# A change to a kernel

A Trainium2 kernel in raw Bass. Each change is traced through the code before it is run; then its result is given, and at the end why.

## The inputs

From the reference program:

~~~python
D_MODEL = 1024
BATCH = 1
SEQ = 256
DEPTH = 2
D_FF = 2816
NORM_EPS = 1e-6
NSA_HEADS = 8
NSA_KV_HEADS = 2
NSA_GROUP = NSA_HEADS // NSA_KV_HEADS
NSA_HEAD_DIM = 64
CMP_BLOCK = 32
CMP_STRIDE = 16
SEL_BLOCK = 64
SEL_TOPK = 16
WINDOW = 512
Q_BLOCK = 128
ROPE_THETA = 10000.0
FORCE_SCORE = 1e4
SSD_HEADS = 16
SSD_HEAD_DIM = 64
SSD_D_INNER = SSD_HEADS * SSD_HEAD_DIM
SSD_GROUPS = 2
SSD_STATE = 128
SSD_CONV = 4
SSD_CHUNK = 128
SSD_NORM_EPS = 1e-5
RWKV_HEAD_DIM = 64
RWKV_HEADS = D_MODEL // RWKV_HEAD_DIM
DECAY_LORA = 64
AAA_LORA = 64
GATE_LORA = 160
RWKV_GN_EPS = 64e-5
N_EVEN = (DEPTH + 1) // 2
N_ODD = DEPTH // 2
NSA_Q_W = NSA_HEADS * NSA_HEAD_DIM
NSA_KV_W = NSA_KV_HEADS * NSA_HEAD_DIM
SSD_XBC = SSD_D_INNER + 2 * SSD_GROUPS * SSD_STATE
IN_SPLITS = (NSA_Q_W, NSA_KV_W, NSA_KV_W, NSA_KV_W, NSA_KV_W, NSA_KV_W, NSA_KV_W,
             NSA_HEADS * 3, SSD_D_INNER, SSD_XBC, SSD_HEADS)
IN_WIDTH = sum(IN_SPLITS)
MIX_OUT_WIDTH = NSA_Q_W + SSD_D_INNER
def setup_inputs(seed=0):
    out = dict(first_inputs(seed))
    for name, value in second_inputs(seed + 1).items():
        if name != "x":
            out[name + "_2"] = value
    return out
def setup_inputs(seed=0):
    import zlib
    import numpy as np
    out = dict(_drawn_inputs(seed))
    spreads = {}
    factors = {'a_cmp_pe_k': 64.0,
     'a_cmp_pe_v': 8.0,
     'c_w1': 8.0,
     'c_w2': 8.0,
     'c_ln_b': 4.487,
     'gdn_norm_w_2': 64.0,
     'moe_group_b_2': 25.653,
     'moe_expert_b_2': 30.569}
    for name, (base, spread) in spreads.items():
        noise = np.random.default_rng([zlib.crc32(name.encode()), seed]).standard_normal(out[name].shape)
        drawn = base * np.exp(spread * noise) if base else spread * noise
        out[name] = __import__('jax').numpy.asarray(drawn.astype(out[name].dtype))
    for name, factor in factors.items():
        out[name] = (out[name] * factor).astype(out[name].dtype)
    return out
~~~

## The kernel

This version passes the check below. Parts that the changes do not touch are left out, as marked.

~~~python
from contextlib import ExitStack
import numpy as np
import concourse.bass as bass
import concourse.mybir as mybir
from concourse.alu_op_type import AluOpType as ALU
F32 = mybir.dt.float32
F32R = mybir.dt.float32r
ACT = mybir.ActivationFunctionType
AX = mybir.AxisListType.X
P = 128
D = 1024
T = 256
# ... lines 13 to 20 left out
FFN_BLOCKS = 2816 // FB
# ... lines 22 to 26 left out
class Pack:
    def __init__(self):
        self.at, self.parts, self.n, self.first = {}, [], 0, 0
    def add(self, name, a):
        a = np.asarray(a)
        full = np.zeros((P, a.shape[1]), np.float32)
        full[:a.shape[0]] = a
        self.at[name] = (self.n, a.shape[1])
        self.parts.append(full)
        self.n += a.shape[1]
    def features(self, name, a):
        self.add(name, np.asarray(a).reshape(-1, P).T)
    def rows(self, name, a):
# ... lines 40 to 51 left out
def shape_constants(pk, gains):
# ... lines 53 to 58 left out
    pk.first = pk.n
    pk.add("ones", np.ones((P, P), np.float32))
    pk.add("half_ones", (s // 64 == t // 64).astype(np.float32))
    pk.add("upto", (s <= t).astype(np.float32))
    pk.add("before", (s < t).astype(np.float32))
    u, v = s % 64, t[:, 0:64]
    pk.add("chunk_ident", (u == v).astype(np.float32))
    pk.add("chunk_upto", (u <= v).astype(np.float32))
# ... lines 67 to 74 stand in the diff
    pk.add("sin", np.sin(ang).astype(np.float32).T[np.arange(P) % 32])
    turn = np.zeros((P, P), np.float32)
    for m in range(P):
# ... lines 78 to 94 left out
    pk, slots = Pack(), []
# ... lines 96 to 199 left out
class Signals:
    def __init__(self, nc, ctx):
        self.nc, self.ctx = nc, ctx
        self.raised, self.engine_of, self.used_in = [], {}, {}
        self.sems, self.counts, self.values = {}, {}, {}
        self.engine, self.stage, self.real = None, "", False
# ... lines 206 to 227 left out
    def up(self, name, *key):
        if not self.real:
            assert self.engine_of.setdefault(name, self.engine) == self.engine, name
            self.used_in.setdefault(name, set()).add(self.stage)
            self.raised.append((name, key))
            return None, 1
        return self.sems[name], 1
    def ge(self, name, *key):
        if not self.real:
            return None, 0
        return self.sems[name], self.values[name, key]
# ... lines 239 to 249 left out
class Banks:
    def __init__(self, k):
        self.k, self.turn, self.place, self.until = k, 0, {}, {}
    def restart(self):
        self.turn, self.until = 0, {}
    def take(self, e, key, *used_up, of=(4, 5, 6, 7)):
        b = of[self.turn % len(of)]
        self.turn += 1
        for signal in self.until.get(b, ()):
            e.wait_ge(*self.k.ge(*signal))
        self.until[b] = used_up
        self.place[key] = b
        return self.k.bank[b]
    def at(self, *key):
        return self.k.bank[self.place.get(key, 0)]
class Weights:
    def __init__(self, k, n_slots):
        self.k, self.n_slots = k, n_slots
        self.loaded = [0] * (RING + MOE_EXTRA)
        self.order, self.where = [], {}
        self.to_load = self.to_use = self.extra_end = 0
# ... lines 271 to 282 left out
    def take(self):
        self.to_use += 1
        return self.to_use - 1
# ... lines 286 to 289 left out
    def done(self, i, *signals):
        loc, mem, _ = self.where[i]
        self.load(loc, mem, *signals)
class Kernel:
    def __init__(self, nc, x_in, w_in, pack_in, out, n_slots, at, first):
        self.nc, self.x_in, self.w_in, self.pack_in, self.out, self.params_at = nc, x_in, w_in, pack_in, out, at
# ... lines 296 to 299 left out
        self.up, self.ge = self.signals.up, self.signals.ge
# ... lines 301 to 303 left out
        sb = lambda n, s, t=F32: c.enter_context(nc.sbuf_tensor(n, s, t))
        self.ring = sb("weight_ring", [P, RING, SLOT])
        self.pk = sb("params_sb", [P, pack_in.shape[1]])
# ... lines 307 to 321 left out
        self.banks = Banks(self)
# ... lines 323 to 326 left out
    def par(self, name, lo=0, n=None, rows=P):
        o, w = self.params_at[name]
        return self.pk[0:rows, o + lo:o + (w if n is None else lo + n)]
# ... lines 330 to 335 stand in the diff
        for i, loc, mem, conditions in self.weights.order:
            if i == 3:
                e.dma_start(self.pk[:, self.first:], self.pack_in[:, self.first:]).then_inc(self.params_in, 16)
            for stage in self.stages:
                if stage.sync_at == i:
                    stage.sync(e)
# ... lines 342 to 344 left out
        for stage in self.stages:
            if stage.sync_at == self.weights.n_slots:
                stage.sync(e)
        last = self.stages[-1].n
        for q in range(TT):
            for f in range(2):
                e.wait_ge(*self.ge("x_new", last, q, f))
# ... lines 352 to 354 left out
        for stage in self.stages:
# ... lines 356 to 362 left out
        for stage in self.in_order():
# ... lines 364 to 367 left out
        for stage in self.in_order():
# ... lines 369 to 372 left out
        for stage in self.in_order():
# ... lines 374 to 377 left out
        for stage in self.in_order():
# ... lines 379 to 394 left out
        on = {"PE": block.tensor, "DVE": block.vector, "ACT": block.scalar, "POOL": block.gpsimd, "SP": block.sync}
# ... lines 396 to 400 left out
def halves(ps, m=2):
# ... lines 402 to 406 left out
class Stage:
    sync_at = -1
    def __init__(self, k):
        self.k, self.n = k, len(k.stages)
        self.mem, self.on_pool = ExitStack(), set()
        self.gain_row = k.h_tok[:, 1, :]
        self.setup()
        self.mem.close()
        k.stages.append(self)
    def sb(self, name, shape, dtype=F32, stack=None):
        return (stack or self.mem).enter_context(self.k.nc.sbuf_tensor(f"{name}_{self.n}", shape, dtype))
# ... lines 418 to 492 left out
        ps = k.banks.take(e, (self.n, key), ("deviation", self.n, key))
# ... lines 494 to 612 left out
        for _ in range(n_slots):
# ... lines 614 to 624 left out
    def split_act(self, e, u):
        k = self.k
        i, src, w, before = self.units[u]
# ... lines 628 to 631 left out
    def split_lo(self, e, u):
        k = self.k
        i, src, w, before = self.units[u]
# ... lines 635 to 672 left out
    def columns_pe(self, e, u, ps, tag=None):
# ... lines 674 to 703 left out
class Ffn(Stage):
    DEEP = 3
    def __init__(self, k, g_in):
        self.g_in = g_in
        super().__init__(k)
# ... lines 709 to 793 left out
    def act(self, e):
# ... lines 795 to 797 left out
        for b in range(FFN_BLOCKS):
# ... lines 799 to 805 left out
            before, behind = self.around_turn(b)
# ... lines 807 to 828 left out
    def dve(self, e):
# ... lines 830 to 834 left out
        for b in range(FFN_BLOCKS):
# ... lines 836 to 841 left out
            before, behind = self.around_turn(b)
            last = b == FFN_BLOCKS - 1
# ... lines 844 to 851 left out
    def pool(self, e):
        self.back_pool(e)
# ... lines 854 to 873 left out
        ps = [self.gate_up_bank(e, 0, q) for q in range(TT)]
# ... lines 875 to 893 left out
        ps = k.banks.take(e, (n, "hidden_T", b), ("hidden_lo", n, b), of=(7,))
# ... lines 895 to 912 left out
        def one(bank, fc, part, w_part, stop=False):
# ... lines 914 to 927 left out
    def pe(self, e):
        k, n = self.k, self.n
        self.begin(e)
        self.turn_in_pe(e, k.x, lambda q, f: (self.x_key(q, f),) if n else (), lambda c: (("source_lo", n, 0, c),))
        self.first_gate_up_pe(e)
        for b in range(FFN_BLOCKS):
            if b + 1 < FFN_BLOCKS:
                self.gate_up_pe(e, b + 1, 0)
            else:
                self.down_pe(e, b - 1)
            self.turn_pe(e, b)
            if b + 1 < FFN_BLOCKS:
                self.gate_up_pe(e, b + 1, 1)
                if b + 2 < FFN_BLOCKS:
                    self.down_pe(e, b)
        self.last_down_pe(e)
# ... lines 944 to 956 left out
    def pe(self, e):
        k, n = self.k, self.n
        self.begin(e)
        self.norm_pe(e)
        self.x_r = self.x_r_in
        for u in range(24):
            part = u % 6 // 2
            empty = (("conv_b", n, u), ("conv_gate", n, u), ("conv_u", n, u))[part]
            ps = k.banks.take(e, (n, "unit", u), empty)
            self.columns_pe(e, u, ps[:, 0:T], "h" if u == 0 else None)
        self.spread_pe(e, k.gain[:, 0, 1, :])
        self.x_r = self.x_r_out
        self.out_rows_pe(e, 24, "out")
# ... lines 970 to 1034 left out
    def pool(self, e):
        k, n, K = self.k, self.n, self.TAPS
        e.memset(self.u_T[:, :, 0:K - 1], 0.0).then_inc(*k.up("conv_zeros", n))
        for c in range(C):
            e.wait_ge(*k.ge("conv_taps", n, c, K - 1))
            e.wait_ge(*k.ge("conv_b", n, 6 * (c // 2) + c % 2))
            e.tensor_tensor(self.out[:, c, :], self.taps[:, c % 2, :], self.b_T[:, c, :], ALU.mult).then_inc(*k.up("conv_out", n, c))
        self.back_pool(e)
class Moe(Stage):
    PAIRS = N_EXP // 2
    def __init__(self, k, layer):
        self.i = layer
        super().__init__(k)
    def setup(self):
        k, sb = self.k, self.sb
# ... lines 1050 to 1063 left out
        inner = ExitStack()
# ... lines 1065 to 1104 left out
        ps = k.banks.take(e, (n, "logits_T"), ("logits_T", n), of=(3,))
# ... lines 1106 to 1115 left out
        ps = k.banks.take(e, (n, "logits"), ("logits_biased", n), of=(1,))
# ... lines 1117 to 1147 left out
    def router_dve(self, e):
# ... lines 1149 to 1157 left out
        tmp, grp, tmp2, els, e1, e2, rest, both = (s[:, :, 8 * j:8 * j + 8] for j in range(1, 9))
        ps = k.banks.at(n, "logits")[:, 0:T].rearrange("p (q f) -> p q f", q=TT)
# ... lines 1160 to 1210 left out
        (i_g, w_g), (i_u, w_u), _ = self.shared_slots[u // 2]
        ps = k.banks.take(e, (n, "shared", u), ("shared_hidden", n, u, 0), of=(4 + u % 3,))
# ... lines 1213 to 1245 left out
        ps = k.banks.take(e, (n, "ranks"), ("over_capacity", n), of=(7,))
# ... lines 1247 to 1254 left out
        ps = k.banks.at(n, "ranks")
# ... lines 1256 to 1300 left out
        ps = k.banks.take(e, (n, "gather", g, m), ("packed_h", n, g, m))
# ... lines 1302 to 1319 left out
        ps = k.banks.take(e, (n, "packed", p), ("packed_hidden", n, p))
# ... lines 1321 to 1345 left out
        ps = k.banks.take(e, (n, "turned", p), ("turned", n, p), ("place_gates", n, p), ("scatter", n, p))
# ... lines 1347 to 1355 left out
        ps = k.banks.at(n, "turned", p)
# ... lines 1357 to 1371 left out
        ps = k.banks.take(e, (n, "down", p, m), ("expert_lo", n, p, m))
# ... lines 1373 to 1396 left out
    def scatter_pe(self, e, p):
# ... lines 1398 to 1400 left out
        last = p == self.PAIRS - 1
# ... lines 1402 to 1412 left out
    def experts_pe(self, e):
        for p in range(self.PAIRS):
            if p == self.PAIRS - 1:
                over = self.overflow_load(e)
            g, before, behind = self.gathers_in(p)
# ... lines 1418 to 1429 left out
    def experts_act(self, e):
        for m in range(4):
            self.gather_act(e, 0, m)
        for p in range(self.PAIRS):
            if p == self.PAIRS - 1:
                over = self.overflow_load(e)
            g, before, behind = self.gathers_in(p)
# ... lines 1437 to 1505 left out
    def overflow_act(self, e, over):
        k, late = self.k, self.late_name
        with self.overflow_begin(e, over):
            self.overflow_wait(e)
            for x in range(N_EXP):
# ... lines 1511 to 1513 left out
                e.activation(self.gate_sb[:, :], k.bank[6][:, 0:T], ACT.Copy).then_inc(*k.up(late("rows"), x))
# ... lines 1515 to 1518 left out
    def overflow_dve(self, e, over):
        k, late = self.k, self.late_name
        with self.overflow_begin(e, over):
# ... lines 1522 to 1529 left out
            for x in range(N_EXP):
                for fc in range(2):
# ... lines 1532 to 1535 left out
                    e.wait_ge(*k.ge(late("rows"), x))
# ... lines 1537 to 1539 left out
    def pe(self, e):
        self.begin(e)
        self.norm_pe(e)
        self.logits_pe(e)
        self.shared_pe(e, 0)
        self.logits_turn_pe(e)
        self.tokens_pe(e)
        self.shared_pe(e, 1)
        self.shared_pe(e, 2)
        self.shared_down_pe(e, 0)
        self.ranks_pe(e)
        self.shared_pe(e, 3)
        self.spread_pe(e, self.k.gain[:, self.i, 3, :])
        for m in range(4):
            self.gather_pe(e, 0, m)
            if m < 3:
                self.shared_down_pe(e, m + 1)
        over = self.experts_pe(e)
        self.overflow_pe(e, over)
    def act(self, e):
        k, n = self.k, self.n
        self.norm_act(e, k.gain[:, self.i, 2, :], k.mod[self.i][:, 3 * C:4 * C])
        self.gate_row_act(e)
        self.tokens_act(e)
        self.shared_act(e, 0)
        self.router_act(e)
        for u in range(1, 4):
            self.shared_act(e, u)
        self.spread_act(e)
        over = self.experts_act(e)
        self.overflow_act(e, over)
        self.back_act(e)
    def dve(self, e):
        k = self.k
        self.norm_dve(e, k.gain[:, self.i, 2, :], k.mod[self.i][:, 3 * C:4 * C])
        self.logits_dve(e)
        self.router_dve(e)
        self.tokens_dve(e)
        for u in range(3):
            self.shared_dve(e, u)
        self.ranks_dve(e)
        self.select_dve(e, 0)
        self.shared_dve(e, 3)
        over = self.experts_dve(e)
        self.overflow_dve(e, over)
        self.back_dve(e, lambda f: k.ge("gain_row", self.n, f))
    def pool(self, e):
        self.back_pool(e)
def four(m):
# ... lines 1589 to 1680 stand in the diff
    return mask.unsqueeze(1).to_broadcast([P, m, 64])
class ChunkInverse:
    def __init__(self, stage, levels, side):
        self.stage, self.k, self.levels, self.side = stage, stage.k, levels, side
        self.steps = 1 + 2 * (len(levels) - 1)
    def at(self, buf, nt, tag, nt_signal, free):
        self.buf, self.nt, self.tag, self.nt_signal, self.free = buf, nt, tag, nt_signal, free
        return self
    def key(self, *what):
        return (self.stage.n, self.tag, self.side, *what)
    def product(self, e, ps, lo, left, right):
        for m in range(4):
            for i in range(2):
                rows = slice(64 * i, 64 * i + 64)
                mm = e.matmul(ps[rows, lo + 64 * m:lo + 64 * m + 64], left(rows, m), right(rows, m), start=True, stop=True)
        return mm
    def pe(self, e, s):
        k, b = self.k, self.buf
        tt, t = (lambda rows, m: b["T"][rows, 0, m, :]), (lambda rows, m: b["T"][rows, 1, m, :])
        x, nl = (lambda rows, m: b["x"][rows, m, :]), (lambda rows, m: b["nl"][rows, m, :])
        if s == 0:
            ps = k.banks.take(e, self.key("t"), ("inv_t", *self.key(0)))
            e.wait_ge(*k.ge("inv_start", *self.key(1)))
            self.product(e, ps, 0, tt, lambda rows, m: k.pk_rows("ident", rows)).then_inc(*k.up("inv_turned", *self.key()))
            return
        l, last = (s + 1) // 2, (s + 1) // 2 == len(self.levels) - 1
        if s % 2:
            ps = k.banks.take(e, self.key("x", l), ("inv_x", *self.key(l)))
            e.wait_ge(*k.ge("inv_nl", *self.key(l)))
            if l == 1:
                e.wait_ge(*k.ge("inv_t", *self.key(0)))
            else:
                e.wait_ge(*k.ge("inv_sum", *self.key(l - 1)))
            self.product(e, ps, 0, nl, t).then_inc(*k.up("inv_nl_t", *self.key(l)))
            return
        ps = k.banks.take(e, self.key("xt", l), ("inv_sum", *self.key(l)))
        e.wait_ge(*k.ge("inv_x", *self.key(l)))
        mm = self.product(e, ps, 0, x, tt)
        if not last:
            mm = self.product(e, ps, 256, tt, x)
        mm.then_inc(*k.up("inv_products", *self.key(l)))
    def act(self, e, s):
        k, b = self.k, self.buf
        if s == 0:
            e.wait_ge(*k.ge("inv_turned", *self.key()))
            e.activation(b["T"][:, 1, :, :], chunked(k.banks.at(*self.key("t"))), ACT.Copy).then_inc(*k.up("inv_t", *self.key(0)))
        elif s % 2:
            l = (s + 1) // 2
            if l > 1:
                e.wait_ge(*k.ge("inv_products", *self.key(l - 1)))
            e.wait_ge(*k.ge("inv_nl_t", *self.key(l)))
            e.activation(b["x"][:, :, :], chunked(k.banks.at(*self.key("x", l))), ACT.Copy).then_inc(*k.up("inv_x", *self.key(l)))
    def dve(self, e, s):
        k, b = self.k, self.buf
        if s == 0:
            e.wait_ge(*k.ge(*self.nt_signal))
            if self.free is not None:
                e.wait_ge(*k.ge(*self.free))
            e.tensor_tensor(b["nl"][:, :, :], self.nt, each(k.par("chunk_level1")), ALU.mult).then_inc(*k.up("inv_start", *self.key(0)))
            e.wait_ge(*k.ge("inv_start", *self.key(0)))
            e.tensor_tensor(b["T"][:, 0, :, :], each(k.par("chunk_ident")), b["nl"][:, :, :], ALU.add).then_inc(*k.up("inv_start", *self.key(1)))
        elif s % 2 == 0:
            l, last = (s + 1) // 2, (s + 1) // 2 == len(self.levels) - 1
            e.wait_ge(*k.ge("inv_products", *self.key(l)))
# ... lines 1745 to 1748 left out
            e.tensor_tensor(T_[:, 0:m, :], T_[:, 0:m, :], chunked(k.banks.at(*self.key("xt", l)), 0, m), ALU.add).then_inc(*k.up("inv_sum", *self.key(l)))
    def pool(self, e, s):
        k, b = self.k, self.buf
        if s % 2 == 0:
            l = s // 2 + 1
            if l >= len(self.levels):
                return
            if l == 1:
                e.wait_ge(*k.ge("inv_start", *self.key(1)))
            else:
                e.wait_ge(*k.ge("inv_nl_t", *self.key(l - 1)))
            e.tensor_tensor(b["nl"][:, :, :], self.nt, each(k.par(f"chunk_level{self.levels[l]}")), ALU.mult).then_inc(*k.up("inv_nl", *self.key(l)))
    def done(self):
        return ("inv_sum", *self.key(len(self.levels) - 1))
class Modulation:
    GROUPS, LAYER = 12, 6
    def __init__(self, k):
        self.k, self.slots, self.written = k, [], {}
# ... lines 1767 to 1775 left out
    def fill(self, e, engine, steps):
        done = self.written.get(engine, 0)
# ... lines 1778 to 1830 left out
class Rwkv(Stage):
    KAPPA = float(np.exp(-0.5))
    LEVELS = (1, 2, 4, 8, 16, 32)
    def setup(self):
        k, sb, w = self.k, self.sb, self.k.weights
# ... lines 1836 to 1843 left out
        inner = ExitStack()
# ... lines 1845 to 1848 left out
        self.product_buffers(inner, depth=3)
# ... lines 1850 to 1857 left out
        for _ in range(2):
# ... lines 1859 to 1861 left out
        inner = ExitStack()
        self.nak, self.rbk, self.tok, self.lv, self.bufs = ([{}, {}] for _ in range(5))
# ... lines 1864 to 1875 left out
        for par in range(2):
# ... lines 1877 to 1880 left out
        for par in range(2):
            self.bufs[par]["T"] = chunk_sb(f"T{par}", 2)
        self.W, self.U = chunk_sb("W", 2), chunk_sb("U", 2)
        self.S, self.Stmp = [isb(f"state{i}", [P, 4, 64]) for i in range(2)], isb("state_sum", [P, 4, 64])
        self.R_kept = isb("R_kept", [P, 4, P])
        inner.close()
        self.inverses = [ChunkInverse(self, self.LEVELS, par) for par in range(2)]
# ... lines 1888 to 1929 left out
        ps = k.banks.take(e, (n, "unit", u), ("rkv", n, u))
# ... lines 1931 to 1964 left out
        for it in range(4):
# ... lines 1966 to 1971 left out
        ps = k.banks.take(e, (n, "mean", p), ("y_less_mean", n, p))
# ... lines 1973 to 1976 left out
        ps = k.banks.take(e, (n, "var", p), ("y_log", n, p))
# ... lines 1978 to 1982 left out
        ps = k.banks.take(e, (n, "gate", m), ("gate_weighed", n, m, 1))
# ... lines 1984 to 1991 left out
        ps = halves(k.banks.at(n, "gate", m))
# ... lines 1993 to 2129 left out
    def act(self, e):
        k, n = self.k, self.n
        al = lambda x: x[:, :, :]
        kk, inv, gs = self.m1, self.xx, self.sg
# ... lines 2134 to 2179 left out
        for it in range(4):
# ... lines 2181 to 2193 left out
    def dve(self, e):
        k, n = self.k, self.n
        h, al = k.h, lambda x: x[:, :, :]
        kk, inv, gs, growth, decay, factor = self.m1, self.xx, self.sg, k.h, k.y, self.m0
# ... lines 2198 to 2221 left out
            e.tensor_scalar(inv[:, 2 * m:2 * m + 2, :], halves(k.banks.at(n, "kk", m)), 1e-24, None, ALU.max).then_inc(*k.up("kk_sums", n, "kk", m))
# ... lines 2223 to 2231 left out
                e.scalar_tensor_tensor(out=al(kk), in0=al(kk), scalar=256.0, in1=al(inv), op0=ALU.mult, op1=ALU.mult).then_inc(*k.up("kk", n))
# ... lines 2233 to 2266 left out
        for it in range(4):
# ... lines 2268 to 2278 left out
    def pool(self, e):
        k, n = self.k, self.n
        e.wait_ge(*k.ge("bonus", n, "bonus", 3))
        e.wait_ge(*k.ge("R", n))
        e.tensor_copy(self.R_kept[:, :, :], self.r[:, 4:8, P:T]).then_inc(*k.up("R_kept", n))
        for it in range(4):
            inv = [self.begin_inverse(par, it) for par in range(2)]
            for s in range(inv[0].steps):
                for v in inv:
                    v.pool(e, s)
        self.back_pool(e)
# ... lines 2290 to 2294 left out
    def cut(self, it, i=None):
# ... lines 2296 to 2302 left out
    def ready_pe(self, e, it, piece):
# ... lines 2304 to 2310 left out
        elif piece == "lv":
# ... lines 2312 to 2315 left out
            for par in range(2):
                for m in range(4):
                    for i in range(2):
                        rows, x = slice(64 * i, 64 * i + 64), 4 * par + m
# ... lines 2320 to 2342 left out
        for name, mask in self.MASKED:
# ... lines 2344 to 2349 left out
    def block_pe(self, e, it):
# ... lines 2351 to 2361 left out
        for i in range(2):
            j, rows = 2 * q + i, feat[i]
# ... lines 2364 to 2417 left out
    def block_act(self, e, it):
# ... lines 2419 to 2430 left out
        for i in range(2):
            rows = slice(64 * i, 64 * i + 64)
# ... lines 2433 to 2449 left out
    def block_dve(self, e, it):
# ... lines 2451 to 2457 left out
        for i in range(2):
            j, rows = 2 * q + i, slice(64 * i, 64 * i + 64)
# ... lines 2460 to 2478 left out
                    e.tensor_tensor(out, self.Stmp[:, :, :], decay, ALU.mult).then_inc(*k.up("state", n, sg, j + 1))
                else:
                    e.tensor_tensor(out, ps, decay, ALU.mult).then_inc(*k.up("state", n, sg, j + 1))
# ... lines 2482 to 2495 left out
class NsaSsd(Stage):
# ... lines 2497 to 2546 left out
        sb = self.sb
        self.dA, self.acs, self.dt_tmp = sb("dA", [P, TT, H]), sb("a_cumsum", [P, TT, H]), sb("dt_tmp", [P, TT, H])
        self.rate, self.dec = sb("a_rate", [P, H]), sb("decay_to_end", [P, H])
        self.xd, self.state = sb("x_dt", [P, TT, D]), sb("state_T", [P, 2, 512])
# ... lines 2551 to 2584 left out
        ps = k.banks.take(e, (n, "rotate", u), ("rope_sin", n, u))
# ... lines 2586 to 2819 left out
    def pair_dve(self, e, q, j, step):
# ... lines 2821 to 2823 left out
        if step == 0:
            mask = k.par(f"causal{q}", 0, nk).unsqueeze(1).to_broadcast([P, 2, nk])
# ... lines 2826 to 2831 left out
            e.tensor_reduce(s[:, 0:4], pb, AX, ALU.max).then_inc(*k.up("probs_max", n, q, j, 0))
            e.wait_ge(*k.ge("probs_max", n, q, j, 0))
            e.tensor_scalar(s[:, 0:4], s[:, 0:4], -self.SCALE, None, ALU.mult).then_inc(*k.up("probs_max", n, q, j, 1))
# ... lines 2835 to 2872 left out
        ps = k.banks.take(e, (n, "cumsum"), ("decay_less", n))
# ... lines 2874 to 2883 left out
        ps = k.banks.take(e, (n, "B_tok"), ("B_tok", n))
# ... lines 2885 to 3013 left out
        ps = k.banks.at(n, "cumsum")
# ... lines 3015 to 3042 left out
    def ssd_pool(self, e):
        k, n = self.k, self.n
        for x in range(4, 8):
# ... lines 3046 to 3048 left out
            e.tensor_tensor(self.grow[:, s, :, :], self.grow[:, s, :, :], four(self.xbc[:, 10 + g, P:2 * P]), ALU.mult).then_inc(*k.up("C_grown", n, x))
    def pe(self, e):
        k, n = self.k, self.n
        self.begin(e)
        self.norm_pe(e)
        self.x_r = self.x_r_in
        self.inputs_pe(e)
        self.attention_pe(e)
        self.ssd_pe(e)
        self.x_r = self.x_r_out
        e.wait_ge(*k.ge("attention_out", n, TT - 1))
        e.wait_ge(*k.ge("mod_row", 8))
        e.wait_ge(*k.ge("mod_added", 7))
        self.out_rows_pe(e, self.out0, "mix", 12)
# ... lines 3063 to 3104 left out
    def pool(self, e):
        self.inputs_pool(e)
        self.ssd_pool(e)
# ... lines 3108 to 3116 stand in the diff
        self.q_T, self.k_T, self.v_T, self.z = (sb(m, [P, C, T]) for m in ("q_T", "k_T", "v_T", "z"))
        self.ba = sb("beta_decay", [P, TT, 16])
        self.g_tmp, self.rate = sb("g_tmp", [P, TT, self.H]), sb("g_rate", [P, self.H])
        self.g_sums, self.kdec = sb("g_cumsum", [P, TT, self.H]), sb("decay_to_end", [P, self.H])
        self.units = []
        inner = ExitStack()
        self.raw, self.taps = self.sb("qkv_raw", [P, 2, K - 1 + T], F32, inner), self.sb("qkv_taps", [P, 2, T], F32, inner)
        self.product_buffers(inner)
        self.x_r_in = self.x_r
        self.plan_units(12, column_half, 1)
        self.plan_units(4, column_half)
        inner.close()
# ... lines 3129 to 3140 stand in the diff
        self.plan_units(4, row_half)
    def conv_of(self, u):
        return u if u < 16 else 16 + (u - 16) // 2 if u % 2 == 0 else None
    def unit_used(self, u):
        return ("z", self.n, (u - 17) // 2) if self.conv_of(u) is None else ("conv_raw", self.n, self.conv_of(u))
# ... lines 3146 to 3163 left out
        ps = k.banks.take(e, (n, "ba", q), ("decay_biased", n, q))
# ... lines 3165 to 3177 left out
        ps = k.banks.take(e, (n, "cumsum"), ("decay_less", n))
# ... lines 3179 to 3238 left out
        k, n, two = self.k, self.n, slice(2 * m, 2 * m + 2)
# ... lines 3240 to 3262 left out
        k, n, two = self.k, self.n, slice(2 * m, 2 * m + 2)
# ... lines 3264 to 3306 left out
        v, ps = self.ba[:, :, 8:16], k.banks.at(n, "ba", q)
# ... lines 3308 to 3326 left out
    def cumsum_dve(self, e):
        k, n = self.k, self.n
        ps = k.banks.at(n, "cumsum")
# ... lines 3330 to 3332 left out
        e.tensor_tensor(self.kdec[:, :], ps[:, 16:24], self.g_sums[:, 0, :], ALU.subtract).then_inc(*k.up("decay_less", n))
    def scaled_dve(self, e, i):
        k, n = self.k, self.n
        x, m = divmod(i, 4)
        dst, two = (self.q_T, self.k_T)[x], slice(2 * m, 2 * m + 2)
# ... lines 3338 to 3345 stand in the diff
        for s in range(3, 16):
            yield from ((0, hg, s) for hg in range(2))
            if s in (5, 7, 9):
                yield from ((1, hg, (s - 5) // 2) for hg in range(2))
        yield from ((0, hg, 16) for hg in range(2))
        for hg in range(2):
            yield 0, hg, 17
            yield 1, hg, 3
        for s in range(4, 18):
# ... lines 3355 to 3360 stand in the diff
        k, n, b = self.k, self.n, self.bufs[hg]
        h0, tq, key = 4 * hg, slice(q * P, (q + 1) * P), (self.n, q, hg)
# ... lines 3363 to 3384 left out
        elif s == 2:
# ... lines 3386 to 3388 left out
            for m in range(4):
                mm = e.transpose(ps[:, m * P:(m + 1) * P], self.v_T[:, h0 + m, tq], k.par("ident"))
            mm.then_inc(*k.up("v_turned", *key))
            if q == 0:
                ps = k.banks.take(e, ("k_tok", *key), ("k_tok", *key))
# ... lines 3394 to 3414 stand in the diff
            e.wait_ge(*k.ge("U_ready", *key))
            e.wait_ge(*k.ge("attn", *key))
            for m in range(4):
                o = ps[:, m * P:(m + 1) * P]
                if q:
                    e.matmul(o, b["state"][:, m, :], b["qd"][:, m, :], start=True, stop=False)
                mm = e.matmul(o, U[:, m, :], b[f"attn{q}"][:, m, :], start=not q, stop=True)
            mm.then_inc(*k.up("o_product", *key))
            if q == 0:
                ps = k.banks.take(e, ("S", *key), ("state_kept", n, 0, hg))
                e.wait_ge(*k.ge("k_tok", *key))
# ... lines 3426 to 3433 left out
    def block_act(self, e, hg, q, s):
        k, n, b, key = self.k, self.n, self.bufs[hg], (self.n, q, hg)
        dec = self.decays_buf(hg, q)[:, :, :]
        if s == 0:
            e.wait_ge(*k.ge("dec_capped", *key))
# ... lines 3439 to 3449 stand in the diff
            e.activation(b["state"][:, :, :], heads4(k.banks.at("S", *key)), ACT.Copy).then_inc(*k.up("state_kept", n, 0, hg))
        if q and hg:
# ... lines 3452 to 3466 left out
            elif s == 15:
                for x in range(2):
                    e.wait_ge(*k.ge("inv_products", n, 1, x, len(self.LEVELS) - 1))
# ... lines 3470 to 3482 left out
    def block_dve(self, e, hg, q, s):
# ... lines 3484 to 3487 left out
        dec, nt, attn, vb = (x[:, :, :] for x in (self.decays_buf(hg, q), b[f"nt{q}"], b[f"attn{q}"], b[f"vb{q}"]))
        if s == 0:
            e.wait_ge(*k.ge("decay_spread", *key))
            e.tensor_tensor(dec, at("decays"), col(self.g_sums[:, q, h0:h0 + 4]), ALU.subtract).then_inc(*k.up("dec_less", *key))
            e.wait_ge(*k.ge("dec_less", *key))
            e.tensor_scalar(dec, dec, 0.0, None, ALU.min).then_inc(*k.up("dec_capped", *key))
# ... lines 3494 to 3500 stand in the diff
            e.wait_ge(*k.ge("attn_product", *key))
            e.tensor_tensor(attn, at("attn"), dec, ALU.mult).then_inc(*k.up("attn_decayed", *key))
        elif s == 2:
            e.wait_ge(*k.ge("v_turned", *key))
            e.tensor_tensor(vb, at("vb"), col(self.ba[:, q, h0:h0 + 4]), ALU.mult).then_inc(*k.up("vb", *key))
            if q == 0:
                e.wait_ge(*k.ge("k_turned", *key))
# ... lines 3508 to 3520 stand in the diff
        if q and hg:
            if s == 9:
# ... lines 3523 to 3535 left out
                for x in range(2):
                    self.out_lo_dve(e, 1, x)
    def block_pool(self, e, hg, q, s):
        k, n, b, key = self.k, self.n, self.bufs[hg], (self.n, q, hg)
        h0, tq = 4 * hg, slice(q * P, (q + 1) * P)
# ... lines 3541 to 3547 stand in the diff
            e.wait_ge(*k.ge("growth", *key))
# ... lines 3549 to 3555 stand in the diff
            self.gated(e, 0, 1)
    def part_of(self, m, q, x):
        return m[:, 4 * x:4 * x + 4, q * P:(q + 1) * P]
    def out_square_act(self, e, q, x):
        k, n = self.k, self.n
        if q == 0:
            e.wait_ge(*k.ge("kg", n, 1, x))
# ... lines 3563 to 3569 left out
    def out_log_act(self, e, q, x):
        k, n = self.k, self.n
        e.wait_ge(*k.ge("o_sums", n, q, x))
        e.activation(self.part_of(self.k_T, q, x), heads4(k.banks.at(n, "o", q, x)), ACT.Ln, scale=1.0 / P, bias=k.par("eps", 0, 1)).then_inc(*k.up("o_log", n, q, x))
# ... lines 3574 to 3595 left out
    def out_lo_dve(self, e, q, x):
        k, n, hi = self.k, self.n, self.part_of(self.x_r_out[:, 0, :, :], q, x)
        e.wait_ge(*k.ge("out_hi", n, q, x))
        e.tensor_tensor(self.part_of(self.x_r_out[:, 1, :, :], q, x), self.part_of(self.q_T, q, x), hi.bitcast(F32), ALU.subtract).then_inc(*k.up("out_lo", n, q, x))
# ... lines 3600 to 3629 left out
    def pe(self, e):
        self.begin(e)
        self.norm_pe(e)
        self.x_r = self.x_r_in
        self.inputs_pe(e)
        for q, hg, s in self.steps():
            self.block_pe(e, hg, q, s)
        for x in range(2):
            self.out_length_pe(e, 1, x)
        self.way_out_pe(e)
    def act(self, e):
        k, n = self.k, self.n
        e.wait_ge(*k.ge("modulation", 1))
        self.x_r = self.x_r_in
        self.norm_act(e, k.gain[:, 1, 0, :], k.mod[1][:, 0:C], lambda c: self.source_hi(e, "h", k.h, c, self.h_key(c)))
        self.split_act(e, 1)
        self.inputs_act(e)
        for q, hg, s in self.steps():
            self.block_act(e, hg, q, s)
        for u in range(self.out0 + 3, self.out0 + C):
            self.split_act(e, u)
        self.back_act(e)
    def dve(self, e):
        k, n = self.k, self.n
        e.wait_ge(*k.ge("modulation", 1))
        self.x_r = self.x_r_in
        self.norm_dve(e, k.gain[:, 1, 0, :], k.mod[1][:, 0:C], lambda c: self.source_lo(e, "h", k.h, c))
        self.split_dve(e, 1)
        self.inputs_dve(e)
        for q, hg, s in self.steps():
            self.block_dve(e, hg, q, s)
        for u in range(self.out0 + 3, self.out0 + C):
            self.split_dve(e, u)
        self.back_dve(e, lambda f: k.ge("gain_row", n, f))
# ... lines 3664 to 3666 left out
    def pool(self, e):
        k, n = self.k, self.n
        e.memset(self.raw[:, :, 0:self.TAPS - 1], 0.0).then_inc(*k.up("conv_zeros", n))
        for q, hg, s in self.steps():
            self.block_pool(e, hg, q, s)
        self.back_pool(e)
# ... lines 3673 to 3700 left out
~~~

## The check

Each version is built for the chip and then run in the instruction-level simulator with its race detector on. The run must end, and the outputs must be finite and agree with the reference within bounds. A version can fail by a data race, a semaphore race, a deadlock, NaN or inf, wrong values, a read of memory that it has not written, or a refusal by the build. The simulator fills memory that was never written with NaN and refuses most reads of bytes that still belong to an earlier tile.

## Change 1, to the kernel above

~~~diff
--- before.py
+++ after.py
@@ -67,8 +67,6 @@
     pk.add("chunk_before", (u < v).astype(np.float32))
     for l in (1, 2, 4, 8, 16, 32):
         pk.add(f"chunk_level{l}", ((u // (2 * l) == v // (2 * l)) & (u % (2 * l) < l) & (v % (2 * l) >= l)).astype(np.float32))
-    for l in (1, 2, 4, 8, 16, 32, 64):
-        pk.add(f"level{l}", ((s // (2 * l) == t // (2 * l)) & (s % (2 * l) < l) & (t % (2 * l) >= l)).astype(np.float32))
     inv = (10000.0 ** (-np.arange(0, 64, 2, dtype=np.float32) / np.float32(64))).astype(np.float32)
     ang = np.arange(T, dtype=np.float32)[:, None] * inv[None, :]
     pk.add("cos", np.cos(ang).astype(np.float32).T[np.arange(P) % 32])
@@ -330,6 +328,9 @@
     def pk_rows(self, name, rows):
         o, _ = self.params_at[name]
         return self.pk[rows, o + rows.start:o + rows.stop]
+    def par_rows(self, name, rows):
+        o, w = self.params_at[name]
+        return self.pk[rows, o:o + w]
     def sync_program(self, e):
         e.dma_start(self.x[:, :, :], self.x_in).then_inc(self.x_in_done, 16)
         e.dma_start(self.pk[:, 0:self.first], self.pack_in[:, 0:self.first]).then_inc(self.first_in, 16)
@@ -1589,92 +1590,6 @@
     return m.unsqueeze(1).to_broadcast([P, 4, P])
 def heads4(ps):
     return ps[:, :].rearrange("p (m t) -> p m t", m=4)
-class Inverse:
-    def __init__(self, stage, levels, side):
-        self.stage, self.k, self.levels, self.side = stage, stage.k, levels, side
-        self.steps = 1 + 2 * (len(levels) - 1)
-    def at(self, buf, nt, tag, nt_signal, t_free, nl_free):
-        self.buf, self.nt, self.tag, self.nt_signal, self.t_free, self.nl_free = buf, nt, tag, nt_signal, t_free, nl_free
-        return self
-    def key(self, *what):
-        return (self.stage.n, self.tag, self.side, *what)
-    def pe(self, e, s):
-        k, b = self.k, self.buf
-        if s == 0:
-            ps = k.banks.take(e, self.key("t"), ("inv_t", *self.key(0)))
-            e.wait_ge(*k.ge("inv_start", *self.key(1)))
-            for m in range(4):
-                mm = e.transpose(ps[:, m * P:(m + 1) * P], b["tt"][:, m, :], k.par("ident"))
-            mm.then_inc(*k.up("inv_turned", *self.key()))
-            return
-        l, last = (s + 1) // 2, (s + 1) // 2 == len(self.levels) - 1
-        if s % 2:
-            ps = k.banks.take(e, self.key("x", l), ("inv_x", *self.key(l)))
-            e.wait_ge(*k.ge("inv_nl", *self.key(l)))
-            if l == 1:
-                e.wait_ge(*k.ge("inv_t", *self.key(0)))
-            else:
-                e.wait_ge(*k.ge("inv_new_t", *self.key(l - 1)))
-            for m in range(4):
-                mm = e.matmul(ps[:, m * P:(m + 1) * P], b["nl"][:, m, :], b["t"][:, m, :], start=True, stop=True)
-            mm.then_inc(*k.up("inv_nl_t", *self.key(l)))
-            return
-        ps = k.banks.take(e, self.key("xt", l), ("inv_new_tt", *self.key(l)))
-        e.wait_ge(*k.ge("inv_x", *self.key(l)))
-        if l > 1:
-            e.wait_ge(*k.ge("inv_new_tt", *self.key(l - 1)))
-        for m in range(4):
-            mm = e.matmul(ps[:, m * P:(m + 1) * P], b["x"][:, m, :], b["tt"][:, m, :], start=True, stop=True)
-        if not last:
-            ps = k.banks.take(e, self.key("tx", l), ("inv_new_t", *self.key(l)))
-            for m in range(4):
-                mm = e.matmul(ps[:, m * P:(m + 1) * P], b["tt"][:, m, :], b["x"][:, m, :], start=True, stop=True)
-        mm.then_inc(*k.up("inv_products", *self.key(l)))
-    def act(self, e, s):
-        k, b = self.k, self.buf
-        if s == 0:
-            if self.t_free is not None:
-                e.wait_ge(*k.ge(*self.t_free))
-            e.wait_ge(*k.ge("inv_turned", *self.key()))
-            e.activation(b["t"][:, :, :], heads4(k.banks.at(*self.key("t"))), ACT.Copy).then_inc(*k.up("inv_t", *self.key(0)))
-        elif s % 2:
-            l = (s + 1) // 2
-            if l > 1:
-                e.wait_ge(*k.ge("inv_products", *self.key(l - 1)))
-            e.wait_ge(*k.ge("inv_nl_t", *self.key(l)))
-            e.activation(b["x"][:, :, :], heads4(k.banks.at(*self.key("x", l))), ACT.Copy).then_inc(*k.up("inv_x", *self.key(l)))
-    def dve(self, e, s):
-        k, b = self.k, self.buf
-        if s == 0:
-            e.wait_ge(*k.ge(*self.nt_signal))
-            if self.nl_free is not None:
-                e.wait_ge(*k.ge(*self.nl_free))
-            e.tensor_tensor(b["nl"][:, :, :], self.nt, four(k.par("level1")), ALU.mult).then_inc(*k.up("inv_start", *self.key(0)))
-            e.wait_ge(*k.ge("inv_start", *self.key(0)))
-            e.tensor_tensor(b["tt"][:, :, :], four(k.par("ident")), b["nl"][:, :, :], ALU.subtract).then_inc(*k.up("inv_start", *self.key(1)))
-        elif s % 2 == 0:
-            l, last = (s + 1) // 2, (s + 1) // 2 == len(self.levels) - 1
-            e.wait_ge(*k.ge("inv_products", *self.key(l)))
-            if not last:
-                if l > 1:
-                    e.wait_ge(*k.ge("inv_new_t", *self.key(l - 1)))
-                e.tensor_tensor(b["t"][:, :, :], b["t"][:, :, :], heads4(k.banks.at(*self.key("tx", l))), ALU.subtract).then_inc(*k.up("inv_new_t", *self.key(l)))
-            if l > 1:
-                e.wait_ge(*k.ge("inv_new_tt", *self.key(l - 1)))
-            e.tensor_tensor(b["tt"][:, :, :], b["tt"][:, :, :], heads4(k.banks.at(*self.key("xt", l))), ALU.subtract).then_inc(*k.up("inv_new_tt", *self.key(l)))
-    def pool(self, e, s):
-        k, b = self.k, self.buf
-        if s % 2 == 0:
-            l = s // 2 + 1
-            if l >= len(self.levels):
-                return
-            if l == 1:
-                e.wait_ge(*k.ge("inv_start", *self.key(1)))
-            else:
-                e.wait_ge(*k.ge("inv_nl_t", *self.key(l - 1)))
-            e.tensor_tensor(b["nl"][:, :, :], self.nt, four(k.par(f"level{self.levels[l]}")), ALU.mult).then_inc(*k.up("inv_nl", *self.key(l)))
-    def done(self):
-        return ("inv_new_tt", *self.key(len(self.levels) - 1))
 def chunked(ps, lo=0, m=4):
     return ps[:, lo:lo + m * 64].rearrange("p (m t) -> p m t", m=m)
 def each(mask, m=4):
@@ -3108,9 +3023,9 @@
         self.back_pool(e)
 class Delta(Stage):
     TAPS, H = 4, 8
-    LEVELS = (1, 2, 4, 8, 16, 32, 64)
-    EARLY = ("nt0", "nt1", "attn0", "vb0", "t", "k_tok")
-    LATE = ("attn1", "vb1", "tt", "x", "nl", "kg", "qd", "state")
+    LEVELS = (1, 2, 4, 8, 16, 32)
+    EARLY = ("nt0", "attn0", "vb0", "k_tok")
+    LATE = ("nt1", "attn1", "vb1", "x", "nl", "kg", "qd", "state")
     def setup(self):
         k, K = self.k, self.TAPS
         sb = self.sb
@@ -3129,12 +3044,17 @@
         self.x_r_out = self.sb("out_hi_lo", [P, 2, C, T], F32R)
         inner = ExitStack()
         self.bufs = [{}, {}]
+        self.inverse_bufs = [{}, {}]
         for names in (self.EARLY, self.LATE):
             for hg in range(2):
                 for m in names:
                     self.bufs[hg][m] = self.sb(f"{m}_{hg}", [P, 4, P], F32, inner)
+                for m in ("nt0", "nt1", "x", "nl") if names == self.EARLY else ():
+                    self.inverse_bufs[hg][m] = self.sb(f"halves_{m}_{hg}", [P, 4, 64], F32, inner)
+        for hg in range(2):
+            self.inverse_bufs[hg]["T"] = self.sb(f"halves_T_{hg}", [P, 2, 4, 64], F32, inner)
         inner.close()
-        self.inverses = [Inverse(self, self.LEVELS, hg) for hg in range(2)]
+        self.inverses = [ChunkInverse(self, self.LEVELS, hg) for hg in range(2)]
         self.out0 = len(self.units)
         self.w_r = self.sb(f"weight_hi_lo{self.out0}", [P, 3, 2, D], F32R)
         self.depth, self.unit0 = 3, self.out0
@@ -3338,8 +3258,8 @@
         e.wait_ge(*k.ge("qk_inverse", n, x, m))
         e.tensor_tensor(dst[:, two, :], dst[:, two, :], (k.y, k.h)[x][:, two, :], ALU.mult).then_inc(*k.up("qk_scaled", n, x, m))
     def run(self, hg, q):
-        n, b = self.n, self.bufs[hg]
-        return self.inverses[hg].at(b, b[f"nt{q}"][:, :, :], q, ("nt_masked", n, q, hg), None, ("U_product", n, 0, hg) if q else None)
+        n, b = self.n, self.inverse_bufs[hg]
+        return self.inverses[hg].at(b, b[f"nt{q}"][:, :, :], q, ("nt_masked", n, q, hg), ("U_product", n, 0, hg) if q else None)
     def steps(self):
         for s in range(3):
             yield from ((0, hg, s) for hg in range(2))
@@ -3355,6 +3275,8 @@
             yield from ((1, hg, s) for hg in range(2))
     def decays_buf(self, hg, q):
         return self.bufs[hg]["state" if q else "x"]
+    def right_side(self, hg, q):
+        return self.bufs[hg]["x" if q else "vb0"]
     def U_buf(self, hg, q):
         return self.bufs[hg]["nl" if q else "x"]
     def block_pe(self, e, hg, q, s):
@@ -3394,21 +3316,33 @@
                 for m in range(4):
                     mm = e.transpose(ps[:, m * P:(m + 1) * P], k_T[:, h0 + m, tq], k.par("ident"))
                 mm.then_inc(*k.up("k_turned", *key))
-        elif s < 16:
+        elif s < 14:
             self.run(hg, q).pe(e, s - 3)
-            if s == 15 and q:
+            if s == 12 and q:
                 ps = k.banks.take(e, ("kgS", *key), ("kgS_beta", *key))
                 e.wait_ge(*k.ge("state_kept", n, 0, hg))
                 e.wait_ge(*k.ge("kg", *key))
                 for m in range(4):
                     mm = e.matmul(ps[:, m * P:(m + 1) * P], b["kg"][:, m, :], b["state"][:, m, :], start=True, stop=True)
                 mm.then_inc(*k.up("kgS_product", *key))
-        elif s == 16:
-            ps = k.banks.take(e, ("U_ready", *key), ("U_ready", *key))
+        elif s == 14:
+            ps = k.banks.take(e, ("U_first", *key), ("U_ready", *key, 0))
             e.wait_ge(*k.ge("vb_less" if q else "vb", *key))
             e.wait_ge(*k.ge(*self.run(hg, q).done()))
             for m in range(4):
-                mm = e.matmul(ps[:, m * P:(m + 1) * P], b["tt"][:, m, :], b["x" if q else "vb0"][:, m, :], start=True, stop=True)
+                mm = e.matmul(ps[0:64, m * P:(m + 1) * P], self.inverse_bufs[hg]["T"][0:64, 0, m, :], self.right_side(hg, q)[0:64, m, :], start=True, stop=True)
+            mm.then_inc(*k.up("U_first", *key))
+        elif s == 15:
+            ps = k.banks.take(e, ("U_part", *key), ("right_side", *key))
+            e.wait_ge(*k.ge("U_ready", *key, 0))
+            for m in range(4):
+                mm = e.matmul(ps[64:128, m * P:(m + 1) * P], b[f"nt{q}"][0:64, m, 64:128], self.U_buf(hg, q)[0:64, m, :], start=True, stop=True)
+            mm.then_inc(*k.up("U_part", *key))
+        elif s == 16:
+            ps = k.banks.take(e, ("U_ready", *key), ("U_ready", *key))
+            e.wait_ge(*k.ge("right_side", *key))
+            for m in range(4):
+                mm = e.matmul(ps[64:128, m * P:(m + 1) * P], self.inverse_bufs[hg]["T"][64:128, 0, m, :], self.right_side(hg, q)[64:128, m, :], start=True, stop=True)
             mm.then_inc(*k.up("U_product", *key))
         elif s == 17:
             ps, U = k.banks.take(e, ("o", *key), ("o", *key)), self.U_buf(hg, q)
@@ -3439,11 +3373,14 @@
             e.activation(dec, dec, ACT.Exp).then_inc(*k.up("decays", *key))
             if q:
                 e.activation(b["kg"][:, :, :], heads4(k.banks.at("decays", *key)), ACT.Exp).then_inc(*k.up("growth", *key))
-        elif 3 <= s < 16:
+        elif 3 <= s < 14:
             self.run(hg, q).act(e, s - 3)
+        elif s == 14:
+            e.wait_ge(*k.ge("U_first", *key))
+            e.activation(self.U_buf(hg, q)[0:64, :, :], heads4(k.banks.at("U_first", *key))[0:64, :, :], ACT.Copy).then_inc(*k.up("U_ready", *key, 0))
         elif s == 16:
             e.wait_ge(*k.ge("U_product", *key))
-            e.activation(self.U_buf(hg, q)[:, :, :], heads4(k.banks.at("U_ready", *key)), ACT.Copy).then_inc(*k.up("U_ready", *key))
+            e.activation(self.U_buf(hg, q)[64:128, :, :], heads4(k.banks.at("U_ready", *key))[64:128, :, :], ACT.Copy).then_inc(*k.up("U_ready", *key))
         elif s == 17 and q == 0:
             e.wait_ge(*k.ge("attn_decayed", n, 1, hg))
             e.wait_ge(*k.ge("state_product", *key))
@@ -3494,7 +3431,7 @@
         elif s == 1:
             e.wait_ge(*k.ge("kk_product", *key))
             e.wait_ge(*k.ge("decays", *key))
-            e.tensor_tensor(nt, at("kk"), dec, ALU.mult).then_inc(*k.up("kk_decayed", *key))
+            e.scalar_tensor_tensor(out=nt, in0=at("kk"), scalar=-1.0, in1=dec, op0=ALU.mult, op1=ALU.mult).then_inc(*k.up("kk_decayed", *key))
             e.wait_ge(*k.ge("beta_spread", *key))
             e.wait_ge(*k.ge("kk_decayed", *key))
             e.tensor_tensor(nt, nt, at("beta"), ALU.mult).then_inc(*k.up("kk_beta", *key))
@@ -3508,13 +3445,17 @@
                 if hg == 0:
                     e.wait_ge(*k.ge("decay_to_end", n))
                 e.tensor_tensor(b["k_tok"][:, :, :], at("k_tok"), col(self.kdec[:, h0:h0 + 4]), ALU.mult).then_inc(*k.up("k_tok", *key))
-        elif s < 16:
+        elif s < 14:
             self.run(hg, q).dve(e, s - 3)
-            if s == 15 and q:
+            if s == 12 and q:
                 e.wait_ge(*k.ge("kgS_product", *key))
                 e.tensor_tensor(b["x"][:, :, :], at("kgS"), col(self.ba[:, q, h0:h0 + 4]), ALU.mult).then_inc(*k.up("kgS_beta", *key))
                 e.wait_ge(*k.ge("kgS_beta", *key))
                 e.tensor_tensor(b["x"][:, :, :], vb, b["x"][:, :, :], ALU.subtract).then_inc(*k.up("vb_less", *key))
+        elif s == 15:
+            e.wait_ge(*k.ge("U_part", *key))
+            rest = self.right_side(hg, q)[64:128, :, :]
+            e.tensor_tensor(rest, rest, heads4(k.banks.at("U_part", *key))[64:128, :, :], ALU.add).then_inc(*k.up("right_side", *key))
         elif s == 17:
             e.wait_ge(*k.ge("o_product", *key))
             e.tensor_copy(k.h[:, h0:h0 + 4, tq], at("o")).then_inc(*k.up("o", *key))
@@ -3541,7 +3482,10 @@
         nt, attn = b[f"nt{q}"][:, :, :], b[f"attn{q}"][:, :, :]
         if s == 1:
             e.wait_ge(*k.ge("kk_beta", *key))
-            e.tensor_tensor(nt, nt, four(k.par("before")), ALU.mult).then_inc(*k.up("nt_masked", *key))
+            for i in range(2):
+                f = slice(64 * i, 64 * i + 64)
+                e.tensor_tensor(self.inverse_bufs[hg][f"nt{q}"][f, :, :], nt[f, :, f], k.par_rows("chunk_before", f).unsqueeze(1).to_broadcast([64, 4, 64]), ALU.mult).then_inc(*(k.up("nt_masked", *key, 0) if i == 0 else k.up("nt_masked", *key)))
+            e.wait_ge(*k.ge("nt_masked", *key))
             e.wait_ge(*k.ge("attn_decayed", *key))
             e.tensor_tensor(attn, attn, four(k.par("upto")), ALU.mult).then_inc(*k.up("attn", *key))
         elif s == 2 and q:
@@ -3549,7 +3493,7 @@
             e.tensor_tensor(b["qd"][:, :, :], self.q_T[:, h0:h0 + 4, tq], b["kg"][:, :, :], ALU.mult).then_inc(*k.up("qd", *key))
             e.wait_ge(*k.ge("qd", *key))
             e.tensor_tensor(b["kg"][:, :, :], self.k_T[:, h0:h0 + 4, tq], b["kg"][:, :, :], ALU.mult).then_inc(*k.up("kg", *key))
-        elif 3 <= s < 16:
+        elif 3 <= s < 14:
             self.run(hg, q).pool(e, s - 3)
         if q and hg and s == 7:
             self.gated(e, 0, 0)
~~~

### Trace

1. The hunks in order.
- `level{l}` masks leave the pack.
- `par_rows` returns `pk[rows, o:o + w]`.
- Class `Inverse` is deleted, with `inv_new_t`, `inv_new_tt`, `t_free`.
- `LEVELS` shrinks to 6; `t` and `tt` go; `nt1` moves from EARLY to LATE.
- New `inverse_bufs`: `nt0`, `nt1`, `x`, `nl` as [P,4,64] in EARLY, `T` as [P,2,4,64] last.
- `run` passes one `free` signal, `U_product` of q=0.
- `right_side` is `x` for q=1, `vb0` for q=0.
- PE: inverse at s=3..13, `kgS` at s=12, new products at s=14, 15, 16.
- ACT: U copied in two halves, at s=14 and s=16.
- DVE: `nt` negated by `scalar_tensor_tensor`; `vb_less` at s=12; add at s=15.
- POOL: two masked diagonal blocks, then a wait on `nt_masked`.

2. Step counts. `steps = 1 + 2*5 = 11`, so inverse steps 0..10 map to s=3..13, matching `s < 14`. At step 10, l=5=`len(levels)-1`, so `done()` is `inv_sum` level 5, raised by DVE at s=13 and waited by PE at s=14. POOL at step 10 has l=6 and returns. The generator still yields q=0: s=0..17 and q=1: s=0,1,2 (after q=0 s=5,7,9), s=3 (after q=0 s=17), s=4..17.

3. Arithmetic. The old code formed `tt = ident - nl` and subtracted; `ChunkInverse` adds, so it needs -N, which the `-1.0` scalar supplies before the beta product. With L the strict lower matrix, U0 = T00·v0 and U1 = T11·(v1 - L10·U0). s=14: lhsT `T[0:64,0,m,:]` is tt00, so out = t00·rhs0. s=15: lhsT `nt[0:64, m, 64:128]` holds -L10 transposed, out = -L10·U0, and DVE adds it. This block has every row index below every column index, so the dropped `before` mask was 1 there; the unmasked rest of `nt` is read only through `chunk_before`. For i=1, `u = s % 64` gives rows 64..127 the same strict mask. The algebra closes.

4. Layout, bytes per partition. Old: EARLY 6×2048 per hg, 24 KiB; LATE 32 KiB; 56 KiB. New: EARLY per hg 4×2048 + 4×1024 = 12 KiB, again 24 KiB; LATE 32 KiB; `T` 2×2048 = 4 KiB more. The pack loses 7×512 = 3584 bytes; net growth is 512 bytes, and the total cannot be formed from the printed lines. EARLY ends at the old boundary, so the LATE buffers after the first two keep their offsets except that `attn1` and `vb1` each move one 2048-byte place up, `nt1` taking the first place.

5. Does `nt1` in LATE get written too early? It is first written at q=1 s=1 by DVE, into the place of old `attn1`, which the same step wrote a few instructions later. New `attn1` sits where old `vb1` was (first written s=2) and `vb1` where `tt` was (first written at q=0 s=3, earlier than q=1 s=2). All these first writes follow q=0 s=5..7 on DVE, behind q=0 s=0..3, where DVE already wrote the LATE buffer `x` as decays. What lies under the block besides product buffers of the closed `inner` is in lines left out. `halves_nt0`, `halves_nt1`, `halves_x` and `halves_nl` take the EARLY area, the first two first written by POOL at s=1 after `kk_beta`.

6. `T` lies 4 KiB past the old end. After `inner.close()`, `w_r` [P,3,2,D] is 24 KiB and starts at the freed base, so it covers exactly EARLY. Does a split into `w_r` during q=1 hit live buffers? This explains moving `nt1`, which PE now reads as late as q=1 s=15. In EARLY, `nt0`, `attn0`, `vb0`, `k_tok` die with q=0. `halves_nt1`, `halves_x`, `halves_nl` live until q=1 s=13: `x` is read by PE at step 10, `nl` at step 9. Old `nt1` and `t` lived in EARLY until old s=13 and s=14. The printed ACT wait at `s == 15`, `inv_products` of both x at level `len(LEVELS)-1` = 5, is raised by PE at s=13 after the last reads of `halves_x` and, in matmul order, `halves_nl`; POOL's last read of `halves_nt1` precedes `inv_nl` level 5, which PE waited on at step 9. That wait closes it. Splits at other steps, if any, are in lines left out.

7. `U_buf(hg,0)` is `bufs["x"]`, also `decays_buf(hg,0)`. ACT writes rows 0:64 at s=14 after `U_first`. The last DVE read of `dec` is `attn_decayed` at s=1; PE waited `inv_sum` 5, raised later on the DVE queue. The Trainium skill, PSUM — Partial Sum Buffer, calls the VectorE queue strict FIFO, and many waited signals lie between. For q=1, `bufs["nl"]` now has no earlier user.

8. `right_side` for q=1 is `bufs["x"]`, which still holds U of q=0 until q=0 s=17. DVE writes it at q=1 s=12 after `kgS_product`; PE waited `state_kept`, which ACT raised after `state_product`, the last matmul on U. Ordered. The inverse uses `halves_x`, so moving this to s=12 collides with nothing.

9. The add at s=15 writes `rest` rows 64:128. PE s=14 read rows 0:64 only. For q=0, `vb` precedes `U_first`, `U_ready 0`, `U_part`, which DVE waits on. PE s=16 waits `right_side`. s=17 waits `U_ready`, raised by ACT after the earlier half, for which PE already waited at s=15.

10. `T` and `halves_nl` reuse at q=1 s=3. DVE waits `free` = `U_product` (q=0), the last matmul on `T[64:128,0]`; matmuls complete in program order per the same skill page. ACT's write of `T[:,1]` follows `inv_turned`, which follows `inv_start` 1. Closed.

11. Banks. Each `take` names its reader: `U_ready 0`, `right_side`, `U_ready`, `kgS_beta`. At s=12 each hg takes two banks (`x` level 5, `kgS`); at s=13 hg0's take waits `inv_x` 5 from ACT at s=12. Every awaited reader belongs to an earlier trip, so no cycle. Half-bank writes use `start=True` and are read only on the written half. Do row tiles collide in one bank? s=14, 15, 16 use one row range each; s=14 and s=16 of one hg share a bank but write different partitions, and each `take` waits for the bank's last reader.

12. Operands. s=15 reads lhsT and rhs from partition 0 and writes PSUM from 64; the Trainium skill, TensorE: Matmul & The Clock Gate, takes the row position from the inputs and the column position from the output, at 0/32/64/96, so (0,64) is allowed. POOL inputs are SBUF and start on the same partition. DVE's new instructions have one PSUM input each.

13. Signals. `nt_masked` is raised twice per trip, with keys `(*key,0)` and `key`, always by POOL: values 1,2 for hg0, 3,4 for hg1. `U_ready` is ACT only; `U_first`, `U_part` PE; `right_side` DVE. The `engine_of` assert holds. `inv_*` names keep the engines they have in `Rwkv`; keys include `stage.n`.

14. No printed line shows a fault. The riskiest new access is the `w_r` split over the `halves_*` buffers in EARLY, closed by the `inv_products` wait at s=15. Space and the left-out waits remain as smaller risks. The forecast is a pass.

Verdict before the run: it passes the check (chance of passing: 66 in 100).

### Result

The version failed with a data race.

~~~text
RaceCondition: Serialization hazard (Pool instruction with Q7 core 4 reading SBUF partitions 64-79 then Pool instruction with Q7 core 0 reading SBUF partitions 64-79): the earlier instruction is Pool instruction #74 and engine Pool is only synchronized with Pool instructions through #73 when the current instruction issues; two Q7 cores both reading, or both writing, the same 16 SBUF partitions at the same time can corrupt data and hang the Pool engine (seen on trn2 hardware). Make the Pool engine wait for the earlier instruction's completion before it issues the current one.
Earlier instruction:
I-34855 :  PL TensorTensor wait:S[probs_max]>=27 out=[dt.float32@attn0_0_8_set:[[512, 128], [1, 512]]] in=[dt.float32@attn0_0_8_set:[[512, 128], [1, 512]], dt.float32@params_sb_set+397:[[5958, 128], [0, 4], [1, 128]]] op=AluOpType.mult  update:S[attn]++1
Current instruction:
I-34858 :  PL TensorTensor out=[dt.float32@halves_nt0_1_8_set+16384:[[256, 64], [1, 256]]] in=[dt.float32@nt0_1_8_set+32832:[[512, 64], [128, 4], [1, 64]], dt.float32@params_sb_set+382093:[[5958, 64], [0, 4], [1, 64]]] op=AluOpType.mult  update:S[C_grown]++1
~~~

## Trying a fix

The message pairs two Pool instructions. The earlier, #74, is the `upto` mask on `attn0_0`: it starts at partition 0, so core 4 takes partitions 64-79. The current one writes `halves_nt0_1` from `nt0_1[64:128]`, the new `i == 1` mask of hg=1. It starts at partition 64, and Pool cores count from there, so core 0 takes 64-79. Pool had waited only on `nt_masked` of hg=0, hence through #73; nothing waited on `attn`. The change's split of the mask by `f` brought this about. The same slip recurs at q=1: hg=0 follows the level 3 `inv_nl` of q=0, hg=1, from s=7, and hg=1 follows `attn` of hg=0. A repair must make Pool wait for the last full-height instruction in all three cases. Waits before the two masks keep the diagonal blocks on Pool; the existing `nt_masked` wait already covers what follows.

~~~diff
--- before.py
+++ after.py
@@ -3483,4 +3483,8 @@
         if s == 1:
             e.wait_ge(*k.ge("kk_beta", *key))
+            if hg:
+                e.wait_ge(*k.ge("attn", n, q, 0))
+            elif q:
+                e.wait_ge(*k.ge("inv_nl", n, 0, 1, 3))
             for i in range(2):
                 f = slice(64 * i, 64 * i + 64)
~~~

Each awaited signal is raised by Pool itself, earlier in its own order, so no deadlock or new count arises. The `i == 0` and `i == 1` masks use cores 0 to 3 on different partitions and need no wait between them. The first trip, q=0 and hg=0, passed this check already. Remaining risk: a fault further on that this one hid, such as a `w_r` split over the `halves_*` buffers, a bank or a half-height product. The trace found those closed, so a pass is likelier than not. Chance of passing: 77 in 100.

The patched version passed the check.

The run confirms the waits on `attn` and `inv_nl` as a set, not singly, and not on a chip. They cure the fault and keep both masks on Pool. The `i == 0` mask, which needs neither, now also waits. "nothing waited on `attn`" is false: PE does at `s == 17`; no Pool wait did. "A repair must make Pool wait" is too strong: Pool masks that all started at partition 0 would need no such wait.

## Why change 1 failed

The deciding rule comes from the message: two Q7 cores may not both read, or both write, the same 16 partitions unordered, whatever the tensors. The Trainium skill, GPSIMD Engine Reference, agrees that consecutive Pool instructions are no barrier between cores. Before the change the printed Delta Pool instructions all started at partition 0, so each core kept its own partitions. Whether two cores meet on trn2 depends on timing; the failing version was not run on a chip.

The trace in hindsight. Step 12 closed the new Pool work with "POOL inputs are SBUF and start on the same partition." That checks one instruction's operands and leaves out its neighbours in the queue. Writing out Pool's instructions across the `s == 1` trips would have shown a full-height one before each `i == 1` block. In the first trip it is the `memset` of `raw`, and the waits that order it stand in left-out lines; in the other three trips no wait covers the last full-height one. Step 1 recorded "then a wait on `nt_masked`" without asking its purpose: it orders the half-height block before the full-height `attn` multiply, and the opposite transition had no such wait.

Step 13's values "1,2 for hg0, 3,4 for hg1" are unsupported: the message shows that increment on `S[C_grown]`, likely a semaphore shared between names. Step 14's "No printed line shows a fault" is false, since the printed `block_pool` lines show it. The access it called riskiest, the `w_r` split over the `halves_*` buffers, raised no fault when the patched version ran.

To carry over. When a change adds or moves a Pool instruction whose start partition differs from that of others in the queue, write out the Pool queue across loop trips. Check that a wait, direct or through other engines, or an explicit drain orders it against each earlier and later Pool instruction that reads, or writes, the same partitions as it does from another start, even on unrelated tensors.
